# A change to a kernel

A Trainium2 kernel in Tile. Each change is traced through the code before it is run; then its result is given, and at the end why.

## The inputs

From the reference program:

~~~python
D_MODEL = 1024
BATCH = 1
SEQ = 2048
DEPTH = 2
GRID_W = 64
CTX_LEN = 256
N_MIXERS = 4
Q_BLOCK = 128
ROPE_BASE = 10000.0
EPS = 1e-6
F32 = jnp.float32
MLA_HEADS = 16
MLA_Q_RANK = 384
MLA_KV_RANK = 256
MLA_NOPE = 64
MLA_ROPE = 32
MLA_V = 64
MLA_WIDTH = MLA_HEADS * MLA_V
GLA_HEADS = 4
GLA_DK = D_MODEL // 2
GLA_DV = D_MODEL
GLA_GATE_RANK = 16
GLA_GATE_NORM = 16.0
GLA_CHUNK = 64
GQA_HEADS = 16
GQA_KV_HEADS = 4
GQA_HEAD_DIM = 64
GQA_WIDTH = GQA_HEADS * GQA_HEAD_DIM
SSD_INNER = 2 * D_MODEL
SSD_HEAD_DIM = 64
SSD_HEADS = SSD_INNER // SSD_HEAD_DIM
SSD_GROUPS = 4
SSD_STATE = 128
SSD_CONV = 5
SSD_CHUNK = 64
SSD_XBC = SSD_INNER + 2 * SSD_GROUPS * SSD_STATE
kernel_name = "hybrid_prefix_dit_mla_gla_gqa_ssd"
~~~

The reference program's inputs, by name, type and shape:

~~~text
x: float32 [1, 2048, 1024]
c: float32 [1, 1024]
ctx: float32 [1, 256, 1024]
c_ctx: float32 [1024]
ada_w: float32 [2, 1024, 3072]
ada_b: float32 [2, 3072]
norm_g: float32 [2, 1024]
final_g: float32 [1024]
mla_w_in: float32 [1, 1024, 1696]
mla_q_norm: float32 [1, 384]
mla_w_uq: float32 [1, 384, 1536]
mla_kv_norm: float32 [1, 256]
mla_w_ukv: float32 [1, 256, 2048]
mla_w_out: float32 [1, 1024, 1024]
gla_w_in: float32 [1, 1024, 3104]
gla_w_gf: float32 [1, 16, 512]
gla_b_gf: float32 [1, 512]
gla_w_gb: float32 [1, 16, 512]
gla_b_gb: float32 [1, 512]
gla_o_norm: float32 [1, 256]
gla_w_out: float32 [1, 1024, 1024]
gqa_w_in: float32 [0, 1024, 2560]
gqa_q_norm: float32 [0, 64]
gqa_k_norm: float32 [0, 64]
gqa_w_out: float32 [0, 1024, 1024]
ssd_w_in: float32 [0, 1024, 5184]
ssd_conv_w: float32 [0, 5, 3072]
ssd_conv_b: float32 [0, 3072]
ssd_dt_bias_f: float32 [0, 32]
ssd_dt_bias_b: float32 [0, 32]
ssd_a_log_f: float32 [0, 32]
ssd_a_log_b: float32 [0, 32]
ssd_d: float32 [0, 32]
ssd_norm: float32 [0, 2048]
ssd_w_out: float32 [0, 2048, 1024]
~~~

## The kernel

This version passes the check below. Parts that the changes do not touch are left out, as marked.

~~~python
import math
from contextlib import ExitStack
import numpy as np
import concourse.bass as bass
import concourse.tile as tile
from concourse import mybir
from concourse._compat import with_exitstack
F32 = mybir.dt.float32
F32R = mybir.dt.float32r
BF16 = mybir.dt.bfloat16
AF = mybir.ActivationFunctionType
ALU = mybir.AluOpType
AX = mybir.AxisListType
PSUM = bass.MemoryType.PSUM
DRAM = bass.MemoryType.DRAM
P = 128
D = 1024
CTX = 256
SEQ = 2048
T = CTX + SEQ
KT = D // P
# ... lines 22 to 24 left out
HEADS = 16
NPAIR = HEADS // 2
CHUNKS = [(0, CTX)] + [(CTX + 512 * i, 512) for i in range(SEQ // 512)]
MLA_COLS = QR + KVR + 64 + D
SCALE = 96 ** -0.5
class K:
# ... lines 31 to 33 left out
    def hi(self, eng, out, in_):
        nc = self.nc
        if eng == "a":
            return nc.scalar.copy(out, in_)
        if eng == "p":
            return nc.gpsimd.tensor_scalar(out, in_, 1.0, 1.0, op0=ALU.mult, op1=ALU.mult)
        return nc.vector.tensor_copy(out, in_)
    def lo(self, eng, out, in_, h):
        e = self.nc.gpsimd if eng == "p" else self.nc.vector
        return e.tensor_tensor(out, in_, h.bitcast(F32), op=ALU.subtract)
    def mm3(self, ps, terms):
        nc = self.nc
        n = len(terms)
        for i, (ah, al, bh, bl) in enumerate(terms):
            nc.tensor.matmul(ps, ah, bh, start=(i == 0), stop=False)
            nc.tensor.matmul(ps, ah, bl, start=False, stop=False)
            nc.tensor.matmul(ps, al, bh, start=False, stop=(i == n - 1))
def modulation_block(k, layer, nb, w, wp, ps, pt, gT, shT, ng, I, sel, condT, gates, gbc_d, bufs, tag="mod_s", bias=None):
    nc = k.nc
    cs = slice(nb * 512, nb * 512 + 512)
    for i in range(2):
        for r in range(4):
            nc.tensor.matmul(ps[32 * r:32 * r + 32, :512], condT[:, 4 * i + r, :], w[4 * i + r], start=(i == 0), stop=(i == 1))
    yield
    if bias is None:
        bias = wp.tile([2, 512], F32, name="mod_b", tag="mod_b", bufs=bufs)
        nc.sync.dma_start(bias, I["ada_b"][layer:layer + 1, cs].to_broadcast([2, 512]))
# ... lines 61 to 67 stand in the diff
        dst = (shT if nb < 2 else gT)[:, k0:k0 + 4, :]
        src = pt[:, :8].rearrange("p (k c) -> p k c", c=2)
        if nb < 2:
            nc.vector.tensor_copy(dst, src)
        else:
            nc.vector.tensor_scalar(dst, src, 1.0, None, op0=ALU.add)
# ... lines 74 to 79 stand in the diff
            nc.sync.dma_start(gbc_d[j, :, (nb - 4) * 512:(nb - 4) * 512 + 512], gs)
def modulation_load(k, layer, nb, wp, dst=None):
    ws = []
    for hf in range(2):
        w = wp.tile([P, 4, 512], F32, name="mod_w", tag="mod_w") if dst is None else dst[:, 4 * hf:4 * hf + 4]
        k.nc.sync.dma_start(w, k.I["ada_w"][layer, hf * 512:hf * 512 + 512, nb * 512:nb * 512 + 512].rearrange("(k p) n -> p k n", p=P))
        ws += [w[:, kk, :] for kk in range(4)]
    return ws
def rstd_col(k, pool, ss, n, mhalf):
    nc = k.nc
    v = pool.tile([P, 1], F32, name="rs_v", tag="rs_v")
    nc.vector.tensor_scalar(v, ss, 1.0 / n, EPS, op0=ALU.mult, op1=ALU.add)
    r = pool.tile([P, 1], F32, name="rs_r", tag="rs_r")
    nc.gpsimd.tensor_tensor(r, v, mhalf, op=ALU.pow)
    return r
def body(ctx, tc, I, out, stop=99, dbg=None):
    nc = tc.nc
    k = K(tc)
    k.I = I
    def pool(name, bufs=2, side="left", space=None):
        kw = dict(name=name, bufs=bufs, side=side, reuse_waits="tile")
        if space is not None:
            kw["space"] = space
        return tc.tile_pool(**kw)
    dram = ctx.enter_context(tc.tile_pool(name="dram", bufs=1, space=DRAM))
    keep = ctx.enter_context(pool("keep", 1))
    ident = keep.tile([P, P], F32, name="ident")
    nc.sync.dma_start(ident, I["ident"])
    ones = keep.tile([P, P], F32, name="ones")
    nc.vector.memset(ones, 1.0)
    onesr = keep.tile([P, 2 * T // P], F32R, name="onesr")
    nc.vector.tensor_copy(onesr, ones[:, 0:2 * T // P])
# ... lines 112 to 115 left out
    gT = [keep.tile([P, KT, 2], F32, name=f"gT{i}") for i in range(2)]
    shT = [keep.tile([P, KT, 2], F32, name=f"shT{i}") for i in range(2)]
    ng = [keep.tile([P, KT], F32, name=f"ng{i}") for i in range(2)]
    conds = ExitStack()
    cnd = conds.enter_context(pool("cond", 1))
    sel = cnd.tile([P, 2 * P], F32, name="sel")
    nc.sync.dma_start(sel, I["sel"])
    condT = cnd.tile([P, KT, 32], F32, name="condT")
    nc.vector.memset(condT, 0.0)
    gbc_d = [dram.tile([2, P, D], F32, name=f"gbc{i}_d") for i in range(2)]
    gate_d = dram.tile([KT, P, T], F32, name="gate_d")
    cqn_d = [dram.tile([P, 5, n], F32, name=f"cqn{c0}_d") for c0, n in CHUNKS]
    kr_d = [dram.tile([32, T], F32, name=f"kr{s}_d") for s in "hl"]
    k_d = [dram.tile([NPAIR, P, n], F32, name=f"k{c0}_d") for c0, n in CHUNKS]
    qn_d = [dram.tile([NPAIR, P, n], F32, name=f"qn{c0}_d") for c0, n in CHUNKS]
    qr_d = [dram.tile([NPAIR, 2, 32, n], F32, name=f"qr{c0}_d") for c0, n in CHUNKS]
    v_d = dram.tile([T, D], F32, name="v_d")
    y0_d = dram.tile([P, 2, 512], F32, name="y0_d")
    o_d = [dram.tile([NPAIR, P, n], F32, name=f"o{c0}_d") for c0, n in CHUNKS]
# ... lines 135 to 143 left out
    def defer(f, n=3):
        pend.append([n, f])
    def tick(n=1):
        for p_ in pend:
            p_[0] -= n
        while pend and pend[0][0] <= 0:
            pend.pop(0)[1]()
    def store(dst, src, n=1):
        defer(lambda: nc.scalar.dma_start(dst, src), n)
# ... lines 153 to 159 left out
    def w_in(dst, c0, n, ws, kt):
        nc.sync.dma_start(ws[:, :n], I["mla_w_in"][kt * P:kt * P + P, c0:c0 + n])
# ... lines 162 to 165 left out
    with pool("p1", 2) as sp, pool("ps1", 2, space=PSUM) as psp:
        crow = sp.tile([16, P], F32, name="crow", tag="tab", bufs=1)
        nc.sync.dma_start(crow[0:8], I["c"][0].rearrange("(k p) -> k p", p=P))
        nc.sync.dma_start(crow[8:16], I["c_ctx"].rearrange("(k p) -> k p", p=P))
        nrow = sp.tile([16, P], F32, name="nrow", tag="rb", bufs=1)
        nc.sync.dma_start(nrow, I["norm_g"].rearrange("l (k p) -> (l k) p", p=P))
        pt = psp.tile([P, 512], F32, name="ptr", tag="ptr")
        nc.tensor.transpose(pt[:, :16], crow, ident[:16, :16])
        nc.scalar.activation(condT[:, :, 0:2], pt[:, :16].rearrange("p (c k) -> p k c", c=2), AF.Silu)
        nc.tensor.transpose(pt[:, 16:32], nrow, ident[:16, :16])
        for i in range(2):
            nc.vector.tensor_copy(ng[i], pt[:, 16 + 8 * i:24 + 8 * i])
        order = (0, 2, 1, 3)
        mb = [sp.tile([2, D], F32, name="mb", tag="xt", bufs=4) for _ in range(2)]
        for i in range(2):
            nc.sync.dma_start(mb[i], I["ada_b"][0:1, i * D:i * D + D].to_broadcast([2, D]))
        mw = {}
        for i, s in enumerate("hl"):
# ... lines 184 to 186 left out
            if i == 0:
                rows0 = normed_rows(k, sp, I["ctx"], 0, CTX, mhalf)
        parts = [w_in(wa_, 0, LAT, sp.tile([P, D], F32, name="ws", tag="h2", bufs=10), kt) for kt in range(KT)]
        blocks = []
        for nb in order:
            pm = [psp.tile([P, 512], F32, name="pj", bufs=4) for _ in range(2)]
            blocks.append(modulation_block(k, 0, nb, mw[nb], sp, pm[0], pm[1], gT[0], shT[0], ng[0], I, sel, condT, 2, gbc_d[0], 2, "s2", mb[nb // 2][:, nb % 2 * 512:nb % 2 * 512 + 512]))
            next(blocks[-1])
            if len(blocks) > 1:
                next(blocks[-2], None)
        for f in parts[:2]:
            f()
        next(blocks[-1], None)
# ... lines 200 to 203 left out
        nc.sync.dma_start(gn[:, 0:3], I["mla_q_norm"].rearrange("(k p) -> p k", p=P))
        nc.sync.dma_start(gn[:, 3:5], I["mla_kv_norm"].rearrange("(k p) -> p k", p=P))
        def kv_weights():
            wu = [wap.tile([P, 4 * D + 2 * CTX], F32R, name=f"wu{s}", tag=f"wa{s}") for s in "hl"]
            w2 = [t[:, 0:4 * D].rearrange("p (f c) -> p f c", f=2) for t in wu]
            for hf in (1, 0):
                for f in range(2):
                    ws = wst.tile([P, D], F32, name="ws", tag="ws")
                    cs = slice(hf * D, hf * D + D)
                    nc.sync.dma_start(ws, I["mla_w_ukv"][f * P:f * P + P, cs])
# ... lines 214 to 222 left out
        for ci, (c0, n) in enumerate(CHUNKS):
            cond = 1 if ci == 0 else 0
            if ci == 0:
                hs = transposed(k, sp, psp, rows0, n, gT[0], shT[0], cond, ident)
# ... lines 227 to 232 left out
            nc.sync.dma_start(tab[:, :n], I["tabk"][:, c0:c0 + n])
            raw = sp.tile([P, 5, 512], F32, name="raw", bufs=1)
            sq = sp.tile([P, 2, 512], F32, name="sq", bufs=1)
            for (w0, m, what) in groups:
                if what == ("g", 4) and ci + 1 < len(CHUNKS):
                    rows = normed_rows(k, sp, I["x"], CHUNKS[ci + 1][0] - CTX, 512, mhalf)
                if what == ("g", 7) and ci + 1 < len(CHUNKS):
                    hs = transposed(k, sp, psp, rows, 512, gT[0], shT[0], 0, ident)
                    ahead = [next(hs) for _ in range(2)]
                ps = psp.tile([P, 512], F32, name="pj", bufs=4)
                if what == ("g", 0) and ci == len(CHUNKS) - 1:
# ... lines 244 to 246 left out
                if what == "kr":
                    t1 = sp.tile([32, 512], F32, name="kt1", tag="s2")
                    t2 = sp.tile([32, 512], F32, name="kt2", tag="s2")
                    nc.vector.tensor_tensor(t1[:, :n], ps[0:32, :n], tab[0:32, :n], op=ALU.mult)
                    nc.vector.tensor_tensor(t2[:, :n], ps[32:64, :n], tab[32:64, :n], op=ALU.mult)
                    nc.gpsimd.tensor_tensor(t1[:, :n], t1[:, :n], t2[:, :n], op=ALU.add)
# ... lines 253 to 258 left out
                elif isinstance(what, int):
                    nc.vector.tensor_copy(raw[:, what, :n], ps[:, :n])
# ... lines 261 to 263 left out
                    else:
                        s2 = sp.tile([P, 512], F32, name="s2", tag="s2")
                        nc.scalar.activation(s2[:, :n], ps[:, :n], AF.Square)
                        nc.gpsimd.tensor_tensor(sq[:, j, :n], sq[:, j, :n], s2[:, :n], op=ALU.add)
                    if what == 4:
                        for j, fs in ((0, range(3)), (1, range(3, 5))):
                            pss = psp.tile([P, 512], F32, name="pss", bufs=1)
                            nc.tensor.matmul(pss[:, :n], ones, sq[:, j, :n], start=True, stop=True)
                            rb = sp.tile([P, 512], F32, name="rb", tag="rb", bufs=1)
                            nc.scalar.activation(rb[:, :n], pss[:, :n], AF.Sqrt, bias=epsc, scale=1.0 / (QR if j == 0 else KVR))
                            nc.vector.reciprocal(rb[:, :n], rb[:, :n])
                            for f in fs:
                                nc.vector.scalar_tensor_tensor(raw[:, f, :n], raw[:, f, :n], gn[:, f:f + 1], rb[:, :n], op0=ALU.mult, op1=ALU.mult)
                        store(cqn_d[ci], raw[:, :, :n], 2)
                else:
                    g = sp.tile([P, 512], F32, name="g", tag="g")
                    nc.scalar.activation(g[:, :n], ps[:, :n], AF.Silu)
                    store(gate_d[what[1], :, c0:c0 + n], g[:, :n], 0)
# ... lines 282 to 284 left out
    w1b.close()
# ... lines 286 to 293 left out
    def load_c3(ci):
        n = CHUNKS[ci][1]
# ... lines 296 to 298 left out
    def q_weights(f, sp):
        for u in range(2):
            ws = sp.tile([P, 768], F32, name="ws3")
            cs = slice(768 * u, 768 * u + 768)
            nc.sync.dma_start(ws, I["mla_w_uq"][f * P:f * P + P, cs])
            k.hi("p", wqh[:, f, cs], ws)
            k.lo("v", wql[:, f, cs], ws, wqh[:, f, cs])
    with pool("p2c", 2, "right") as cp, pool("p2", 2) as sp, pool("ps2", 6, space=PSUM) as psp:
        def load_c(ci):
            c0, n = CHUNKS[ci]
# ... lines 309 to 311 left out
        def latent(ci):
            n = CHUNKS[ci][1]
            cq = cqs.pop(ci)
            ch = cp.tile([P, 2, 512], F32R, name="ch")
            cl = cp.tile([P, 2, 512], F32R, name="cl")
            for f in range(2):
                k.hi("p", ch[:, f, :n], cq[:, f, :n])
                k.lo("v", cl[:, f, :n], cq[:, f, :n], ch[:, f, :n])
            if ci + 2 < len(CHUNKS):
                cqs[ci + 2] = load_c(ci + 2)
            lat[ci] = (ch, cl)
        cqs = {ci: load_c(ci) for ci in range(1, 3)}
        lat = {0: c_first}
        for ci, (c0, n) in enumerate(CHUNKS):
            ch, cl = lat.pop(ci)
# ... lines 327 to 330 left out
            for t in range(n // P):
                ts = slice(t * P, t * P + P)
                vs = sp.tile([P, D], F32, name="vs", bufs=3)
                for g in range(2):
                    ps = psp.tile([P, 512], F32, name="pj")
                    gs = slice(D + g * 512, D + g * 512 + 512)
                    k.mm3(ps, [(ch[:, f, ts], cl[:, f, ts], wuh[:, f, gs], wul[:, f, gs]) for f in range(2)])
# ... lines 338 to 340 left out
            for pr in range(NPAIR):
                if pr == 2 and ci + 1 < len(CHUNKS):
                    latent(ci + 1)
                ps = psp.tile([P, 512], F32, name="pj")
                ws = slice(pr * P, pr * P + P)
                k.mm3(ps[:, :n], [(wuh[:, f, ws], wul[:, f, ws], ch[:, f, :n], cl[:, f, :n]) for f in range(2)])
                kk = sp.tile([P, 512], F32, name="kk", bufs=6)
                k.hi("a" if pr % 2 else "v", kk[:, :n], ps[:, :n])
                tick()
                store(k_d[ci][pr], kk[:, :n])
        tick(9)
    w1a.close()
# ... lines 353 to 355 left out
    qsp = att_q.enter_context(pool("qs", 4, "right"))
    pmp = att_q.enter_context(pool("pmx", 3, "right", PSUM))
# ... lines 358 to 360 left out
    def key_rows():
        for j in range(2):
            for i, r0, s in ((0, 0, 0), (0, 32, 1), (1, 0, 0)):
                tc.keep_in_program_order(nc.sync.dma_start(kr[i][64 * j + r0:64 * j + r0 + 32, :].bitcast(F32), kr_d[s]))
            tc.keep_in_program_order(nc.sync.dma_start(kr[1][64 * j + 32:64 * j + 33, :].bitcast(F32), onesr[:, 0:T // P].bitcast(F32)))
    steps = [(pr, ci) for pr in range(NPAIR) for ci in range(len(CHUNKS))]
    vts, qss, live = {}, {}, {}
    def load_k(pr, ci):
        c0, n = CHUNKS[ci]
        kf = qsp.tile([P, 2, 512], F32, name="kf", tag="qf", bufs=2)
        nc.sync.dma_start(kf[:, 0, :n], k_d[ci][pr])
        def put():
            dst = [kb[pr % 2][s][:, c0:c0 + n] for s in range(2)]
            i_ = k.hi("p", dst[0], kf[:, 0, :n])
            if pr == 0 and ci < 2:
                tc.keep_in_program_order(i_)
            k.lo("p", dst[1], kf[:, 0, :n], dst[0])
        return put
    def load_q(si):
        pr, ci = steps[si]
        c0, n = CHUNKS[ci]
        qf = qsp.tile([P, 2, 512], F32, name="qf", tag="qf", bufs=2)
        nc.sync.dma_start(qf[:, 0, :n], qn_d[ci][pr])
        for j in range(2):
# ... lines 385 to 391 stand in the diff
        return put
    tasks, puts = [], []
    def fetch(limit=2):
        if puts and (len(puts) == limit or not tasks):
            puts.pop(0)()
# ... lines 397 to 405 stand in the diff
            mx = qsp.tile([P, 8, 5], F32, name="mx", bufs=2)
            kh = kb[pr % 2][0]
            npart = -(-keys // 512)
            for t in range(nq):
                for b in range(npart):
                    w = min(512, keys - b * 512)
                    bs = slice(b * 512, b * 512 + w)
                    ps = [pmp.tile([P, 512], F32, name="pmx") for _ in range(2)]
# ... lines 414 to 434 stand in the diff
                                  ("ch3", [P, 3, 512], F32R, 2), ("cl3", [P, 3, 512], F32R, 2)):
            sp.tile(shp, dt, name=n_, bufs=bufs)
        def latent(ci):
            n = CHUNKS[ci][1]
            cq = cq3.pop(ci) if ci in cq3 else load_c3(ci)
            ch = sp.tile([P, 3, 512], F32R, name="ch3")
            cl = sp.tile([P, 3, 512], F32R, name="cl3")
            for f in range(3):
                i_ = k.hi("p", ch[:, f, :n], cq[:, f, :n])
                if ci == 0:
                    tc.keep_in_program_order(i_)
                k.lo("v", cl[:, f, :n], cq[:, f, :n], ch[:, f, :n])
            lat[ci] = (ch, cl)
        lat = {}
        latent(0)
        def feed():
            nonlocal fed, due
            due += 0.82
# ... lines 453 to 458 stand in the diff
                key_rows()
                tasks += [(load_k, (0, c)) for c in range(len(CHUNKS))] + [(load_q, (0,)), (load_q, (1,))]
            if ci == 3:
                tasks.append((load_q, (2,)))
            for pr in range(NPAIR):
                if pr == 1 and ci + 1 < len(CHUNKS):
                    latent(ci + 1)
                if (ci == 1 and pr % 2 == 0) or (ci == 2 and pr < 5) or (ci == 3 and pr in (2, 4)):
                    fetch()
                ps = psp.tile([P, 512], F32, name="pj")
                ws = slice(pr * P, pr * P + P)
                k.mm3(ps[:, :n], [(wuh[:, f, ws], wul[:, f, ws], ch[:, f, :n], cl[:, f, :n]) for f in range(3)])
                kk = sp.tile([P, 512], F32, name="kk", bufs=4)
                k.hi("a", kk[:, :n], ps[:, :n])
                tick()
                store(qn_d[ci][pr], kk[:, :n])
                if ci >= 3 or (ci == 2 and pr >= 4):
                    feed()
            tab = sp.tile([P, 2, 512], F32, name="tabq", bufs=1)
            nc.sync.dma_start(tab[:, :, :n], I["tab"][:, :, c0:c0 + n])
            for g in range(2):
                pab = []
                for r in range(2):
                    ps = psp.tile([P, 512], F32, name="pj")
                    ws = slice(D + (2 * g + r) * P, D + (2 * g + r) * P + P)
                    k.mm3(ps[:, :n], [(wuh[:, f, ws], wul[:, f, ws], ch[:, f, :n], cl[:, f, :n]) for f in range(3)])
                    pab.append(ps)
                for r in range(2):
                    t1 = sp.tile([P, 512], F32, name="t1", bufs=4)
                    t2 = sp.tile([P, 512], F32, name="t2")
                    nc.vector.tensor_tensor(t1[:, :n], pab[r][:, :n], tab[:, 0, :n], op=ALU.mult)
                    nc.vector.tensor_tensor(t2[:, :n], pab[1 - r][:, :n], tab[:, 1, :n], op=ALU.mult)
                    nc.gpsimd.tensor_tensor(t1[:, :n], t1[:, :n], t2[:, :n], op=(ALU.subtract if r == 0 else ALU.add))
                    tick()
                    store(qr_d[ci][4 * g:4 * g + 4, :, 16 * r:16 * r + 16, :].rearrange("q h d t -> (q h) d t"), t1[:, :n])
                    if ci >= 2:
                        feed()
                        feed()
        tick(9)
    wq_.close()
    if stop <= 2:
        dbg(locals())
        return
    assert len(qss) == 3 and not tasks and not puts
    wo = {}
    tc.keep_in_program_order(nc.scalar.preload_act_table_set("natural_log_exp_and_others"))
    with pool("p3", 2) as sp, pool("ps3", 2, space=PSUM) as psp:
        def load_v(pr):
# ... lines 507 to 576 stand in the diff
            nc.sync.dma_start(of, o_d[0][:, :, 0:P].rearrange("k p t -> p k t"))
            oh, ol = [qsp.tile([P, KT, P], F32R, name=f"o0{s}", tag="qf", bufs=2) for s in "hl"]
            k.hi("a", oh, of)
            k.lo("v", ol, of, oh)
            return oh, ol
        def first_y(oh, ol):
            ps = [pmp.tile([P, 512], F32, name="pmx") for _ in range(2)]
            for kt in range(KT):
                for u in range(2):
# ... lines 586 to 592 stand in the diff
        def out_load(b):
            raw = []
            for u in range(2):
                ws = sp.tile([P, 2, D], F32, name="wso", tag="mod_w")
                r0 = 512 * b + 256 * u
                nc.sync.dma_start(ws, I["mla_w_out"][r0:r0 + 256, :].rearrange("(k p) n -> p k n", p=P))
                raw += [ws[:, 0, :], ws[:, 1, :]]
            return raw
        def out_weights(b, raw):
            w = kvp.tile([P, 8 * D], F32R, name=f"wo{b}", tag=f"kbs{b}")
            w2 = [w[:, 4 * D * s:4 * D * s + 4 * D].rearrange("p (k n) -> p k n", k=4) for s in range(2)]
            for kt in range(4):
                k.hi("a", w2[0][:, kt, :], raw[kt])
                k.lo("p" if kt == 2 else "v", w2[1][:, kt, :], raw[kt], w2[0][:, kt, :])
# ... lines 607 to 654 stand in the diff
        dbg(locals())
        att.close()
        return
    gla = ExitStack()
    wg = gla.enter_context(pool("wg", 1))
    gps = ExitStack()
    pjp = gps.enter_context(pool("psgp", 3, "right", PSUM))
    w4 = [wg.tile([P, 4096], F32R, name=f"w4{i}") for i in range(4)]
    win = [[w4[2 * g + s][:, 0:3072].rearrange("p (k c) -> p k c", c=384) for s in range(2)] for g in range(2)]
    gw = w4[0][0:96, 3072:4096].rearrange("p (d c) -> p d c", d=2)
    wr = [w4[1 + s][:, 3072:3840].rearrange("p (k c) -> p k c", c=96) for s in range(2)]
    def prep(h, sp, g, wbufs=2):
        cs = slice(96 + h * 768 + 384 * g, 480 + h * 768 + 384 * g)
        for kt in range(KT):
            ws = sp.tile([P, 512], F32, name="wsg", tag="wsg", bufs=wbufs)
            wv = ws[:, 0:384]
            nc.sync.dma_start(wv, I["gla_w_in"][kt * P:kt * P + P, cs])
            i_ = k.hi("a" if h == 0 else "p", win[g][0][:, kt, :], wv)
            j_ = k.lo("v", win[g][1][:, kt, :], wv, win[g][0][:, kt, :])
            if h == 0:
                tc.keep_in_program_order(i_)
                tc.keep_in_program_order(j_)
# ... lines 677 to 679 left out
    def prep_all(sp):
# ... lines 681 to 684 left out
        nc.sync.dma_start(ws[:, :7 * 64], I["masks"].rearrange("p l t -> p (l t)"))
# ... lines 686 to 688 left out
        nc.sync.dma_start(gbias, I["gla_b_g"])
        for q in range(2):
            ws = sp.tile([P, 512], F32, name="wsg", tag="wsg", bufs=4)
            wv = ws[:, 0:384].rearrange("p (k c) -> p k c", c=96)
            nc.sync.dma_start(wv, I["gla_w_in"][512 * q:512 * q + 512, 0:96].rearrange("(k p) c -> p k c", p=P))
# ... lines 694 to 696 left out
        for d in range(2):
            ws = sp.tile([P, 512], F32, name="wsg", tag="wsg", bufs=4)
            wt = sp.tile([P, 512], F32R, name="wsh", tag="wsg", bufs=4)
            nc.sync.dma_start(ws[0:96, :], I["gla_w_g"][:, d, :])
# ... lines 701 to 704 left out
    with pool("p4", 2) as sp, pool("ps4", 2, space=PSUM) as psp:
# ... lines 706 to 710 left out
        sp.tile([P, D], BF16, name="junk", tag="junk", bufs=1)
        sp.tile([P, 512], F32, name="wsg", tag="wsg", bufs=4)
        def finish_rows(t, ps, xt):
            yt = sp.tile([P, D], F32, name="yt", tag="yt")
            for u in range(2):
                us = slice(u * 512, u * 512 + 512)
                nc.vector.tensor_tensor(yt[:, us], ps[u], gb0[:, us], op=ALU.mult)
            nc.gpsimd.tensor_tensor(xt, xt, yt, op=ALU.add)
# ... lines 719 to 722 left out
        def to_hT(t, xh):
            cond = 1 if t < 2 else 0
            for u in range(2):
                pt = psp.tile([P, 512], F32, name="ptr4", tag="ptr4")
                ks = slice(4 * u, 4 * u + 4)
                for i in range(4):
                    nc.tensor.transpose(pt[:, i * P:i * P + P], xh[:, (4 * u + i) * P:(4 * u + i) * P + P], ident)
                nc.vector.tensor_tensor(hf[:, ks, :], pt.rearrange("p (k t) -> p k t", t=P), gT[1][:, ks, cond:cond + 1].to_broadcast([P, 4, P]), op=ALU.mult)
                nc.gpsimd.tensor_tensor(hf[:, ks, :], hf[:, ks, :], shT[1][:, ks, cond:cond + 1].to_broadcast([P, 4, P]), op=ALU.add)
# ... lines 732 to 737 left out
            of = sp.tile([P, KT, P], F32, name="of", tag="of")
# ... lines 739 to 741 left out
        held = []
        ofs = {t: load_o(t) for t in range(1, 3)}
        parts = {}
        def split_o(t):
            of = ofs.pop(t)
# ... lines 747 to 752 left out
        for t in range(NT):
            ts = slice(t * P, t * P + P)
            if t in (0, 2):
                nc.sync.dma_start(gb0, gbc_d[0][1 if t == 0 else 0])
            xt = sp.tile([P, D], F32, name="xt4", tag="xt4")
            nc.sync.dma_start(xt, I["ctx"][0, ts, :] if t < 2 else I["x"][0, t * P - CTX:t * P - CTX + P, :])
            ps = []
            if t == 0:
                y0 = sp.tile([P, 2, 512], F32, name="y0", tag="yt")
                nc.sync.dma_start(y0, y0_d)
                ps = [y0[:, u, :] for u in range(2)]
            if t:
                oh, ol = parts.pop(t)
            if 0 < t < NT - 1:
                split_o(t + 1)
            for u in range(2 if t else 0):
                us = slice(u * 512, u * 512 + 512)
                p_ = psp.tile([P, 512], F32, name="py", bufs=3)
                k.mm3(p_, [(oh[:, kt, :], ol[:, kt, :], wo[kt][0][:, us], wo[kt][1][:, us]) for kt in range(KT)])
                ps.append(p_)
            while held and t > 1:
                to_hT(*held.pop(0))
            held.append((t, finish_rows(t, ps, xt)))
            if t >= 6 and t % 2 == 0:
                next(pre, None)
        to_hT(*held.pop())
        for _ in pre:
            pass
    att.close()
    if stop <= 4:
        dbg(locals())
        gps.close()
        gla.close()
# ... lines 786 to 793 left out
    def terms(ps, ts):
        n = len(ts)
        for i, (ah, al, bh, bl) in enumerate(ts):
# ... lines 797 to 803 left out
    def load_h(ci):
        c0 = 256 * ci
        pair = []
        for s in range(2):
            ht = gp.tile([P, KT, 256], F32R, name=f"ht{s}", tag=f"ht{s}{loads[0] % 2}", bufs=1)
            nc.sync.dma_start(ht.bitcast(F32), h_d[s][ci])
            pair.append(ht)
        loads[0] += 1
        return [(pair[0][:, kt, :], pair[1][:, kt, :]) for kt in range(KT)]
    def ranks(ci, hk):
        c0 = 256 * ci
        ps = pjp.tile([P, 512], F32, name="pp")
        yield from terms(ps[:96, :256], [(wr[0][:, kt, :], wr[1][:, kt, :], hk[kt][0], hk[kt][1]) for kt in range(KT)])
# ... lines 817 to 822 left out
        c0 = 256 * ci
        ps = pjp.tile([P, 512], F32, name="pp")
# ... lines 825 to 848 left out
        ps = pjp.tile([P, 512], F32, name="pp")
# ... lines 850 to 894 left out
    sp = cst.enter_context(pool("co", 2, "right"))
# ... lines 896 to 900 left out
        c0 = 0 if blk < 0 else CTX + blk * 512
# ... lines 902 to 926 left out
    def khat_rows(e, nch):
        w = nch * P
        pt = psp.tile([P, 512], F32, name="pk", tag="pk")
# ... lines 930 to 947 left out
    def core(h, after=None):
# ... lines 949 to 955 left out
        for bi, blk in enumerate(order):
# ... lines 957 to 963 left out
            add = updates(kh, v, chunks)
# ... lines 965 to 998 left out
        def four(t, ps=slice(None)):
# ... lines 1000 to 1004 left out
                nc.vector.tensor_copy(half(c["at"], 1, True), four(pg, slice(64, 128)))
# ... lines 1006 to 1010 left out
        def begin(blk):
            while q_at[0] < 16 * h + 2 * blk + 2 + (h == 3):
                next(proj, None)
            qk, b, v, tot, _ = block(h, blk, (0, 1), True)
# ... lines 1015 to 1021 left out
            c["at"] = sp.tile([P, 512], F32, name="at", tag="at", bufs=1)
# ... lines 1023 to 1025 left out
        def gate(c):
            gt = sp.tile([P, 4, 256], F32, name="gt8", tag="gt8", bufs=1)
# ... lines 1028 to 1034 left out
            nc.vector.tensor_tensor(c["gt"], c["gt"], sg, op=ALU.mult)
# ... lines 1036 to 1040 left out
        add = updates(kh, v, (0, 1))
# ... lines 1042 to 1050 left out
        for blk in range(4):
# ... lines 1052 to 1069 left out
            add = updates(c["kh"], c["v"], [i for i in range(4) if 4 * blk + i < 15])
# ... lines 1071 to 1080 left out
            for i2 in range(2):
                po = psp.tile([P, 2, 256], F32, name="po", tag="po", bufs=1)
# ... lines 1083 to 1086 left out
                    nc.tensor.matmul(po[:, i1, :], c["at"][:, cs], c["v"][:, i, :], start=True, stop=False)
# ... lines 1088 to 1099 left out
                nc.vector.scalar_tensor_tensor(osb[:, i, :], osb[:, i, :], rr[:, i:i + 1], c["gt"][:, i, :], op0=ALU.mult, op1=ALU.mult)
# ... lines 1101 to 1110 left out
    done = 0
# ... lines 1112 to 1122 left out
    def out_rows(t):
        rs_ = slice(t * P, t * P + P)
        on = fp.tile([P, D], F32, name="on")
# ... lines 1126 to 1130 left out
        for u in range(2):
            pt = fps.tile([P, 512], F32, name="ptr6", bufs=1)
# ... lines 1133 to 1164 left out
        for _ in prev:
# ... lines 1166 to 1177 left out
        for kt in range(4):
# ... lines 1179 to 1201 left out
    for _ in proj:
        pass
    for _ in first:
# ... lines 1205 to 1209 left out
    for _ in out_w(1, fp, "ws6", D):
# ... lines 1211 to 1213 left out
        for _ in range(round(2 * w)):
            if ready[0] and next(tail, None) is False:
                break
    for _ in tail:
# ... lines 1218 to 1231 left out
def norm_rows(k, sp, xt, mhalf, dst=None):
# ... lines 1233 to 1237 left out
    nc.gpsimd.tensor_scalar(xt if dst is None else dst, xt, r, 1.0, op0=ALU.mult, op1=ALU.mult)
def transposed(k, sp, psp, xs, n, gT, shT, cond, ident):
    nc = k.nc
    for kt in range(KT):
        pt = psp.tile([P, 512], F32, name="ptr", tag="ptr")
# ... lines 1243 to 1304 left out
~~~

## The check

Each version is built for the chip and then run in the instruction-level simulator with its race detector on. The run must end, and the outputs must be finite and agree with the reference within bounds. A version can fail by a data race, a semaphore race, a deadlock, NaN or inf, wrong values, a read of memory that it has not written, or a refusal by the build. The simulator fills memory that was never written with NaN and refuses most reads of bytes that still belong to an earlier tile. Tile gives a tile its slot at its first write; tiles of one tag take their slots in the order in which the code first writes them, while other ready work may be reordered; a deadlock over slots is found when the kernel is built.

## Change 1, to the kernel above

~~~diff
--- before.py
+++ after.py
@@ -61,7 +61,11 @@
     m = wp.tile([P, 512], F32, name="mod_s", tag=tag, bufs=bufs)
     nc.scalar.copy(m, ps[:, :512])
     nc.vector.tensor_tensor(m[0:2, :], m[0:2, :], bias, op=ALU.add)
+    bank = pt if callable(pt) else lambda pt=pt: pt
+    if callable(pt):
+        yield
     if nb < 4:
+        pt = bank()
         for kk in range(4):
             nc.tensor.matmul(pt[:, 2 * kk:2 * kk + 2], m[:, kk * P:kk * P + P], sel[:, 0:2 * P:P], start=True, stop=True)
         k0 = (nb % 2) * 4
@@ -74,6 +78,7 @@
             nc.vector.tensor_tensor(dst, dst, ng[:, k0:k0 + 4].unsqueeze(2).to_broadcast([P, 4, 2]), op=ALU.mult)
     else:
         for j in range(gates):
+            pt = bank()
             nc.tensor.matmul(pt, sel[:, j * P:j * P + P], m, start=True, stop=True)
             gs = wp.tile([P, 512], F32, name="mod_g", tag="mod_g", bufs=1)
             nc.scalar.copy(gs, pt)
@@ -385,7 +390,7 @@
             for u in range(2):
                 nc.sync.dma_start(qf[64 * j + 32 * u:64 * j + 32 * u + 32, 1, :n], qr_d[ci][pr, j])
         def put():
-            qs = qsp.tile([P, 2, 2, 512], F32R, name="qs", tag="qs")
+            qs = qsp.tile([P, 2, 2, n], F32R, name="qs", tag=f"qs{n}", bufs=3 if n == 512 else 1)
             k.hi("p", qs[:, 0, :, :n], qf[:, :, :n])
             k.lo("p", qs[:, 1, :, :n], qf[:, :, :n], qs[:, 0, :, :n])
             qss[si] = qs
@@ -397,9 +402,10 @@
         if tasks:
             f, a = tasks.pop(0)
             puts.append(f(*a))
+    closes = []
     def maxima():
         for si, (pr, ci) in enumerate(steps):
-            c0, n = CHUNKS[ci]
+            n = CHUNKS[ci][1]
             nq = n // P
             keys = CTX if ci == 0 else T
             qs = qss[si]
@@ -414,21 +420,29 @@
                     for i, kk in enumerate((kh, kr[0])):
                         for j in range(2):
                             js = slice(64 * j, 64 * j + 64)
-                            nc.tensor.matmul(ps[j][:, :w], qs[js, 0, i, t * P:t * P + P], kk[js, bs], start=(i == 0), stop=(i == 1))
+                            pe_op(nc.tensor.matmul(ps[j][:, :w], qs[js, 0, i, t * P:t * P + P], kk[js, bs], start=(i == 0), stop=(i == 1)))
                     for j in range(2):
-                        nc.vector.reduce_max(mx[:, j * nq + t, b:b + 1], ps[j][:, :w], axis=AX.X)
+                        pe_op(nc.vector.reduce_max(mx[:, j * nq + t, b:b + 1], ps[j][:, :w], axis=AX.X))
+                    if (t, b) == (nq - 1, npart - 1):
+                        closes.append(close(si, qs, mx, nq, npart))
                     yield
-            mc = qsp.tile([P, 8], F32, name="mc", bufs=2)
-            nc.vector.reduce_max(mc[:, :2 * nq], mx[:, :2 * nq, :npart], axis=AX.X)
-            pt = pmp.tile([P, 512], F32, name="pmx")
-            nc.tensor.transpose(pt[:2 * nq, :P], mc[:, :2 * nq], ident)
-            mr = qsp.tile([8, P], F32R, name="mr", bufs=2)
-            nc.vector.tensor_scalar(mr[:2 * nq, :], pt[:2 * nq, :P], -1.0, None, op0=ALU.mult)
-            for j in range(2):
-                nc.sync.dma_start(qs[64 * j + 32:64 * j + 33, 1, 1, :n].bitcast(F32), mr[j * nq:j * nq + nq, :].bitcast(F32))
-            yield
+    def close(si, qs, mx, nq, npart):
+        n = nq * P
+        mc = qsp.tile([P, 8], F32, name="mc", bufs=2)
+        pe_op(nc.vector.reduce_max(mc[:, :2 * nq], mx[:, :2 * nq, :npart], axis=AX.X))
+        yield
+        pt = pmp.tile([P, 512], F32, name="pmx")
+        pe_op(nc.tensor.transpose(pt[:2 * nq, :P], mc[:, :2 * nq], ident))
+        yield
+        mr = qsp.tile([8, P], F32R, name="mr", bufs=2)
+        pe_op(nc.vector.tensor_scalar(mr[:2 * nq, :], pt[:2 * nq, :P], -1.0, None, op0=ALU.mult))
+        for j in range(2):
+            nc.sync.dma_start(qs[64 * j + 32:64 * j + 33, 1, 1, :n].bitcast(F32), mr[j * nq:j * nq + nq, :].bitcast(F32))
+    pinned = False
+    def pe_op(i_):
+        return tc.keep_in_program_order(i_) if pinned else i_
     stream = maxima()
-    fed, lead, due = 0, 36, 0.0
+    fed, lead, due = 0, 30, 0.0
     with pool("p2q", 2) as sp, pool("ps2q", 5, space=PSUM) as psp:
         wuh, wul = wqh, wql
         for n_, shp, dt, bufs in (("kk", [P, 512], F32, 4), ("t1", [P, 512], F32, 4), ("t2", [P, 512], F32, 2), ("tabq", [P, 2, 512], F32, 1),
@@ -453,6 +467,9 @@
             while fed < min(due, lead):
                 fed += 1
                 next(stream, None)
+                while closes:
+                    for _ in closes.pop():
+                        pass
         for ci, (c0, n) in enumerate(CHUNKS):
             ch, cl = lat.pop(ci)
             if ci == 1:
@@ -507,70 +524,81 @@
             vt = sp.tile([P, NT, P], F32, name="vt")
             nc.sync.dma_start(vt, v_d[:, pr * P:pr * P + P].rearrange("(t p) c -> p t c", p=P))
             vts[pr] = vt
+        RING = 9
+        ring = sp.tile([P, RING, 2, 512], F32, name="pe", bufs=1)
         def scores(si, kt, nk):
             pr, ci = steps[si]
-            c0, n = CHUNKS[ci]
+            n = CHUNKS[ci][1]
             kh, kl = kb[pr % 2]
             qs = qss[si]
             if kt == 0:
                 gt = sp.tile([P, 512], F32, name="gt")
-                nc.sync.dma_start(gt[:, :n], gate_d[pr, :, c0:c0 + n])
-                acc = [sp.tile([P, 2, 512], F32, name=f"acc{e}", tag=f"acc{e}", bufs=1) for e in range(2)]
-                live[si] = dict(gt=gt, acc=acc, seen=[[], []], pe={})
-            st_ = live[si]
+                nc.sync.dma_start(gt[:, :n], gate_d[pr, :, CHUNKS[ci][0]:CHUNKS[ci][0] + n])
+                live[si] = dict(gt=gt, acc=sp.tile([P, 2, 512], F32, name="acc"), seen=[])
             st = psp.tile([P, 2, 512], F32, name="st", bufs=2)
             ks = slice(kt * P, kt * P + P)
             terms = [(kh, 0, 0, 64), (kh, 1, 0, 64), (kl, 0, 0, 64), (kr[0], 0, 1, 64), (kr[1], 1, 1, 33)]
             for i, (a, s, r, m) in enumerate(terms):
                 for j in range(2):
                     js = slice(64 * j, 64 * j + m)
-                    nc.tensor.matmul(st[:, j, :n], a[js, ks], qs[js, s, r, :n], start=(i == 0), stop=(i == len(terms) - 1))
-            pe = sp.tile([P, 2, 512], F32, name="pe", bufs=8)
+                    pe_op(nc.tensor.matmul(st[:, j, :n], a[js, ks], qs[js, s, r, :n], start=(i == 0), stop=(i == len(terms) - 1)))
+            pe = ring[:, slot(si, kt)]
             nc.scalar.activation(pe[:, :, :n], st[:, :, :n], AF.Exp, scale=SCALE)
-            st_["pe"][kt] = pe
-            e = 1 if kt % 2 == 1 and 2 < nk and kt < nk - 2 else 0
-            seen, acc, eng = st_["seen"][e], st_["acc"][e], (nc.vector, nc.gpsimd)[e]
-            if len(seen) == 1:
-                eng.tensor_tensor(acc[:, :, :n], seen[0][:, :, :n], pe[:, :, :n], op=ALU.add)
-            elif len(seen) > 1:
-                eng.tensor_tensor(acc[:, :, :n], acc[:, :, :n], pe[:, :, :n], op=ALU.add)
-            seen.append(pe)
-            if kt == nk - 1 and st_["seen"][1]:
-                nc.vector.tensor_tensor(st_["acc"][0][:, :, :n], st_["acc"][0][:, :, :n], st_["acc"][1][:, :, :n], op=ALU.add)
+            if nk == 2 or kt % 6 > 2:
+                add(si, pe)
+        def slot(si, kt):
+            pr, ci = steps[si]
+            return (75 * pr + (3 + 18 * (ci - 1) if ci else 0) + kt) % RING
+        def add(si, part):
+            n = CHUNKS[steps[si][1]][1]
+            st_ = live[si]
+            st_["seen"].append(part)
+            if len(st_["seen"]) > 1:
+                a = st_["seen"][0] if len(st_["seen"]) == 2 else st_["acc"]
+                nc.gpsimd.tensor_tensor(st_["acc"][:, :, :n], a[:, :, :n], part[:, :, :n], op=ALU.add)
+        def thirds(si, kt):
+            part = sp.tile([P, 2, 512], F32, name="part", bufs=1)
+            s0 = slot(si, kt)
+            for j in range(2):
+                for c in (0, 256):
+                    src = ring[:, s0:s0 + 3, j, c:c + 256].rearrange("p s c -> p c s")
+                    pe_op(nc.vector.tensor_reduce(part[:, j, c:c + 256], src, axis=AX.X, op=ALU.add))
+            add(si, part)
         def values(si, kt, nk):
             pr, ci = steps[si]
             n = CHUNKS[ci][1]
             st_ = live[si]
             if kt == 0:
                 st_["po"] = psp.tile([P, 512], F32, name="po", bufs=1)
-            po, pe, vt = st_["po"], st_["pe"][kt], vts[pr]
+            po, pe, vt = st_["po"], ring[:, slot(si, kt)], vts[pr]
             for j in range(2):
-                nc.tensor.matmul(po[64 * j:64 * j + 64, :n], vt[:, kt, 64 * j:64 * j + 64], pe[:, j, :n], start=(kt == 0), stop=(kt == nk - 1))
-            if kt == nk - 1:
-                st_["ob"] = sp.tile([P, 512], F32, name="ob")
-                nc.scalar.copy(st_["ob"][:, :n], po[:, :n])
+                pe_op(nc.tensor.matmul(po[64 * j:64 * j + 64, :n], vt[:, kt, 64 * j:64 * j + 64], pe[:, j, :n], start=(kt == 0), stop=(kt == nk - 1)))
+        def gated(si):
+            n = CHUNKS[steps[si][1]][1]
+            st_ = live[si]
+            st_["ob"] = sp.tile([P, 512], F32, name="ob")
+            pe_op(nc.vector.tensor_tensor(st_["ob"][:, :n], st_["po"][:, :n], st_["gt"][:, :n], op=ALU.mult))
         def finish(si):
             pr, ci = steps[si]
-            c0, n = CHUNKS[ci]
+            n = CHUNKS[ci][1]
             st_ = live.pop(si)
-            acc, ob = st_["acc"][0], st_["ob"]
+            acc, ob = st_["acc"], st_["ob"]
             pss = pmp.tile([P, 512], F32, name="pmx")
             for j in range(2):
-                nc.tensor.matmul(pss[64 * j:64 * j + 64, :n], ones[:, 0:64], acc[:, j, :n], start=True, stop=True)
+                pe_op(nc.tensor.matmul(pss[64 * j:64 * j + 64, :n], ones[:, 0:64], acc[:, j, :n], start=True, stop=True))
             rs = sp.tile([P, 512], F32, name="rs", bufs=1)
-            nc.gpsimd.tensor_tensor(ob[:, :n], ob[:, :n], st_["gt"][:, :n], op=ALU.mult)
             nc.scalar.activation(rs[:, :n], pss[:, :n], AF.Ln)
             nc.scalar.activation(rs[:, :n], rs[:, :n], AF.Exp, scale=-1.0)
-            yield
-            nc.vector.tensor_tensor(ob[:, :n], ob[:, :n], rs[:, :n], op=ALU.mult)
+            nc.gpsimd.tensor_tensor(ob[:, :n], ob[:, :n], rs[:, :n], op=ALU.mult)
             (nc.scalar if si == len(steps) - 1 else nc.sync).dma_start(o_d[ci][pr, :, :], ob[:, :n])
         def mods():
             for layer, nb in [(0, 4), (0, 5)] + [(1, nb) for nb in range(6)]:
                 w = modulation_load(k, layer, nb, sp)
                 yield
-                pm = [pmp.tile([P, 512], F32, name="pmx") for _ in range(2)]
-                for _ in modulation_block(k, layer, nb, w, sp, pm[0], pm[1], gT[layer], shT[layer], ng[layer], I, sel, condT, 2 - layer, gbc_d[layer], 1):
-                    pass
+                bank = lambda: pmp.tile([P, 512], F32, name="pmx")
+                for i, _ in enumerate(modulation_block(k, layer, nb, w, sp, bank(), bank, gT[layer], shT[layer], ng[layer], I, sel, condT, 2 - layer, gbc_d[layer], 1)):
+                    if i:
+                        yield
                 yield
         def first_o():
             of = sp.tile([P, KT, P], F32, name="of0", tag="vt")
@@ -586,7 +614,7 @@
                     us = slice(u * 512, u * 512 + 512)
                     for i, (a, b) in enumerate(((oh, 0), (oh, 1), (ol, 0))):
                         nc.tensor.matmul(ps[u], a[:, kt, :], wo[kt][b][:, us], start=(kt == i == 0), stop=(kt == KT - 1 and i == 2))
-            y0 = sp.tile([P, 2, 512], F32, name="y0", tag="pe", bufs=8)
+            y0 = ring[:, 0]
             for u in range(2):
                 nc.scalar.copy(y0[:, u, :], ps[u])
             nc.scalar.dma_start(y0_d, y0)
@@ -607,48 +635,65 @@
                 wo[4 * b + kt] = (w2[0][:, kt, :], w2[1][:, kt, :])
         items = [(si, kt, (CTX if ci == 0 else T) // P) for si, (pr, ci) in enumerate(steps) for kt in range((CTX if ci == 0 else T) // P)]
         load_v(0)
-        total = sum(21 if ci else 3 for _, ci in steps)
-        rate = total / len(items)
+        rate = (sum(20 if ci else 2 for _, ci in steps) - fed) / (len(items) - 24)
         fed0 = fed
-        done = []
-        extra = mods()
-        nv = 0
-        for i in range(len(items) + 2):
-            if i < len(items):
-                si, kt, nk = items[i]
-                if steps[si][1] == 1 and kt == 6 and steps[si][0] + 1 < NPAIR:
-                    tasks += [(load_k, (steps[si][0] + 1, c)) for c in range(len(CHUNKS))]
-                    load_v(steps[si][0] + 1)
-                if kt == 0:
-                    if si + 3 < len(steps):
-                        tasks.insert(sum(f is load_q for f, _ in tasks), (load_q, (si + 3,)))
-                if i % 3 == 1:
-                    fetch(1)
-                while fed < min(lead, fed0 + 0.1 * i) + rate * (i + 1):
-                    fed += 1
-                    next(stream, None)
-                if i > 40 and i % 20 == 10 and i < len(items) - 80:
-                    next(extra, None)
-                scores(si, kt, nk)
-                if i == len(items) - 70:
-                    raw = out_load(0)
-                if i == len(items) - 60:
-                    out_weights(0, raw)
-                if i == len(items) - 40:
-                    raw = out_load(1)
-                if i == len(items) - 30:
-                    o0 = first_o()
-            if i >= 2 and (items[i - 2][1] % 3 == 2 or items[i - 2][1] == items[i - 2][2] - 1):
-                for si, kt, nk in items[nv:i - 1]:
-                    values(si, kt, nk)
-                    if kt == nk - 1:
-                        done += [(i + 1 + u, g) for g in [finish(si)] for u in range(2)]
-                nv = i - 1
-            if i == len(items) + 1:
-                out_weights(1, raw)
-                first_y(*o0)
-            while done and (done[0][0] <= i or i == len(items) + 1):
-                next(done.pop(0)[1], None)
+        pinned = True
+        done, extra, nv, nb = [], mods(), 0, 0
+        def burst(i, end=False):
+            nonlocal nv, nb
+            group = items[nv:i]
+            nv = i
+            nb += 1
+            cl = list(closes)
+            closes.clear()
+            for c in cl:
+                next(c)
+            for si, kt, nk in group:
+                values(si, kt, nk)
+            while done:
+                finish(done.pop(0))
+            if nb > 4 and nb % 3 == 0 and i < len(items) - 70:
+                next(extra, None)
+            for c in cl:
+                next(c)
+            for si, kt, nk in group:
+                if nk > 2 and kt % 6 == 0:
+                    thirds(si, kt)
+            si, kt, nk = group[-1]
+            if kt == nk - 1:
+                gated(si)
+                done.append(si)
+            for c in cl:
+                next(c, None)
+        for i, (si, kt, nk) in enumerate(items):
+            if steps[si][1] == 1 and kt == 6 and steps[si][0] + 1 < NPAIR:
+                tasks += [(load_k, (steps[si][0] + 1, c)) for c in range(len(CHUNKS))]
+                load_v(steps[si][0] + 1)
+            if kt == 0 and steps[si][1]:
+                large = [s for s in range(si, len(steps)) if steps[s][1]][1:3]
+                for s in range(large[0] + 1, large[1] + 1) if len(large) == 2 else ():
+                    tasks.insert(sum(f is load_q for f, _ in tasks), (load_q, (s,)))
+            if i % 3 == 1:
+                fetch(1)
+            while fed < fed0 + rate * (i + 1):
+                fed += 1
+                next(stream, None)
+            scores(si, kt, nk)
+            if i == len(items) - 70:
+                raw = out_load(0)
+            if i == len(items) - 60:
+                out_weights(0, raw)
+            if i == len(items) - 40:
+                raw = out_load(1)
+            if i == len(items) - 30:
+                o0 = first_o()
+            if i and (items[i - 1][1] % 6 == 5 or items[i - 1][1] == items[i - 1][2] - 1):
+                burst(i)
+        burst(len(items))
+        out_weights(1, raw)
+        for si in done:
+            finish(si)
+        first_y(*o0)
     att_q.close()
     conds.close()
     if stop <= 3:
~~~

### Trace

1. Hunks in order.
   - modulation_block: `pt` may be callable; adds one more yield and a fresh bank per use.
   - put(): tag `qs{n}`, 3 slots at n = 512 and 1 at n = 256.
   - maxima: `pe_op` wraps the PE and DVE work. The tail becomes generator `close`, queued in `closes`. The per-step extra yield goes, and lead goes from 36 to 30.
   - feed: drains `closes` at once.
   - p3: nine-slot `ring` replaces tag pe. acc has 2 slots, `part` has 1, and `thirds`, `gated` and a shorter `finish` appear. mods yields in the middle.
   - first_y: y0 is `ring[:, 0]`.
   - Main loop: new rate, `pinned = True`, and `burst` every six items.

2. modulation_block. The phase 1 callers pass a tile, so `bank` returns it and the yield count stays the same. In mods, i = 0 passes over the first yield and i = 1 yields out. By then `nc.scalar.copy(m, ps[:, :512])` has been written, so no pmx bank is held for a later reader. The gate loop takes a bank for each j, each read by `nc.scalar.copy(gs, pt)` straight after. This closes.

3. qs slots. Large steps are 1, 2, 3, 4, 6, and so on. With 3 slots, step 4 reuses step 1's and step 6 reuses step 2's. The puts follow fetch(1) at i % 3 == 1:
   - i = 2 inserts q3, loaded at 4 and put at 7.
   - i = 8 appends five load_k, fetched from 10 on.
   - i = 20 inserts q4, loaded at 22 and put at 25.
   - i = 38 inserts q5 and q6, because large is [4, 6] and range(5, 7) follows. q5 is loaded at 40 and put at 43; q6 is put at 46.

   Step 1's scores end at item 19 and step 2's at item 37, so both reuses come after the last reader. The 256-column slot of step 0 is free long before 43. No fault here.

4. Ring. For ci > 0, slot = (75pr + 3 + 18(ci-1) + kt) % 9. For kt = 0, 6, 12 the start is a multiple of 3, so `s0:s0 + 3` never passes 9. A group is six items, and scores(i) comes one ahead of its burst, so seven slots are live out of nine. A pair takes 75 positions, which skips one after the small step. Items with kt % 6 > 2 are added in scores and the other three in thirds, so all 18 are counted once. Small steps add both tiles. tensor_reduce runs on DVE with SBUF operands along the free axis, which is legal. `gated` has one PSUM input, po, and one SBUF input, gt. This closes.

5. Space. qs goes from 4 x 8 KiB to 3 x 8 + 4, which is -4 KiB. In p3, pe's 32 KiB and the two acc tiles' 8 KiB become 36 + 8 + 4, which is +8 KiB. The net is +4 KiB. The totals include tiles on lines left out, so no sum can be formed. PSUM stays at 3 + 4 + 1 = 8 banks.

6. The fed counter at the end of phase 2. Feeds: ci = 2 gives 4 + 8, ci = 3 gives 8 + 8, and ci = 4 gives 8 + 8, so 44 in all. 44 x 0.82 = 36.08, capped by lead at 30, so fed0 = 30. Ticks per pair are 2 + 4 x 20 = 82, and 656 in total. Items are 8 x 74 = 592. rate = 626 / 568 = 1.1021. During this phase `while closes` drains at once, so every mx whose step has completed is read before the stream goes on.

7. Does the queued `close` leave mx too long? `mx = qsp.tile([P, 8, 5], F32, name="mx", bufs=2)` is unchanged. Its last reader is `reduce_max(mc[...], mx[...])`, the first part of close, and that is now issued only by `next(c)` in a burst. Step s + 2 takes step s's slot at its first reduce_max. Between two large steps there are 20 ticks, about 18 items, so a burst always falls between. Across a pair boundary the middle step is small and has only 2 ticks.
   - Tick 82 ends step 4 (pair 0, ci 4) and queues close(4).
   - Ticks 83 and 84 are step 5 (pair 1, ci 0). They take the other mx slot, and tick 84 queues close(5).
   - Tick 85 is the first tick of step 6 and needs step 4's mx slot.

8. Is there a burst between tick 82 and tick 85? A burst comes in iteration i when item i-1 has kt % 6 == 5 or ends its step. For pair 0 that is i = 2, 8, 14, 20, 26, 32, 38, 44, 50. The loop `while fed < fed0 + rate * (i + 1)` gives:
   - i = 44: bound 30 + 49.59 = 79.59, so fed is 80. The burst comes here, and step 4 is not finished.
   - i = 46: bound 81.80, so fed is 82. close(4) is queued.
   - i = 47: bound 82.90, so fed is 83.
   - i = 48: bound 84.003, so fed is 85. Tick 85 is issued.
   - i = 50: fed reaches 87, and only then does the burst issue close(4).

   Even if rounding held tick 85 back to i = 49 (bound 85.1), it would still precede the burst at 50. Both qss[5] and qss[6] exist by i = 46 (step 3), so no Python lookup stops this path.

9. Can the scheduler save it by moving close(4)'s reduce ahead? `pinned = True` stands before the main loop, so both instructions go through `tc.keep_in_program_order`: tick 85's `pe_op(nc.vector.reduce_max(mx[...], ...))` and the later `pe_op(nc.vector.reduce_max(mc[...], ...))`. Both are on VectorE. The first waits for a free mx slot. Step 4's slot is released only after the second, and step 5's mx too is read only by close(5), in the same burst. The second is held behind the first by program order. That is a cycle. The two slots hold steps 4 and 5, and neither can be released.

10. Remaining places. `close` holds one pmx bank from its transpose to its `mr` read in the same burst, with only thirds and gated between, and neither takes a pmx bank. In that burst close(4) and close(5) would together hold two banks of three. y0 in `ring[:, 0]` is written after the last burst's readers in code. `finish` reads acc after the last add, and live.pop comes after `gated`. None of these fails earlier.

11. Weighing. The mx cycle depends only on counts fixed at build time, so it holds on every schedule. The small possible risk ahead of it is the unseen space total, with net growth of 4 KiB. The forecast is that the build finds a deadlock over the mx slots at the first pair boundary, when step 6's first reduce_max waits on step 4's close.

Verdict before the run: it deadlocks (chance of passing: 4 in 100).

### Result

The version deadlocked.

~~~text
DeadlockException: Deadlock detected!
Tile vt_7269 (needed by I-7270, InstDMACopy from kernel.py::525) is waiting for a slot of tag 'vt' (without tag= or offset=, a tile's tag is its name) of pool 'p3' (bufs=2); all of that tag's slots are held by vt_5067, vt_5262.
Tile mod_w_7314 (needed by I-7315, InstDMACopy from kernel.py::90) is waiting for a slot of tag 'mod_w' (without tag= or offset=, a tile's tag is its name) of pool 'p3' (bufs=2); all of that tag's slots are held by mod_w_5947, mod_w_5949.
Tile mod_b_7815 (needed by I-7816, InstDMACopy from kernel.py::60) is waiting for a slot of tag 'mod_b' (without tag= or offset=, a tile's tag is its name) of pool 'p3' (bufs=1); all of that tag's slots are held by mod_b_6442.
Tile qs_6706 (needed by I-6707, InstTensorScalarPtr from kernel.py::39) is waiting for a slot of tag 'qs512' of pool 'qs' (bufs=3); all of that tag's slots are held by qs_5238, qs_5726, qs_6301.
Tile kf_7271 (needed by I-7272, InstDMACopy from kernel.py::376) is waiting for a slot of tag 'qf' of pool 'qs' (bufs=2); all of that tag's slots are held by qf_6631, qf_7112.
Tile gt_7056 (needed by I-7057, InstDMACopy from kernel.py::536) is waiting for a slot of tag 'gt' (without tag= or offset=, a tile's tag is its name) of pool 'p3' (bufs=2); all of that tag's slots are held by gt_6074, gt_6576.
Tile mx_6354 (needed by I-6361, InstTensorReduce from kernel.py::425) is waiting for a slot of tag 'mx' (without tag= or offset=, a tile's tag is its name) of pool 'qs' (bufs=2); all of that tag's slots are held by mx_5841, mx_6324.
Tile pmx_6377 (needed by I-6379, InstMatmult from kernel.py::423) is waiting for a slot of tag 'pmx' (without tag= or offset=, a tile's tag is its name) of pool 'pmx' (bufs=3); all of that tag's slots are held by pmx_6355, pmx_6356, pmx_6376.
If the tiles on a line above must be live at the same time, raise bufs= for their tag or give some of them another tag.
  line 1303, in kernel: with tile.TileContext(nc) as tc:
~~~

## Trying a fix

Steps 7 to 9 found it. The message's mx_6354, needed by I-6361 (the tensor-reduce at line 425), is step 6's tile; mx_5841 and mx_6324 are those of steps 4 and 5. Three are live across a pair boundary, so the tag needs a third slot.

~~~diff
--- before.py
+++ after.py
@@ -410,5 +410,5 @@
             keys = CTX if ci == 0 else T
             qs = qss[si]
-            mx = qsp.tile([P, 8, 5], F32, name="mx", bufs=2)
+            mx = qsp.tile([P, 8, 5], F32, name="mx", bufs=3)
             kh = kb[pr % 2][0]
             npart = -(-keys // 512)
~~~

Step 6 takes the third slot, and step 7 starts 20 ticks later, after a burst has released two. One burst closes at most two steps, which the two mc slots, two mr slots and three pmx banks can hold. The slot costs 160 bytes a partition in pool qs, where the qs tiles gave back 4 KiB. The 4 KiB of net growth in p3 and a fault hidden behind the deadlock remain as risks; both look smaller than the gain. Chance of passing: 85 in 100.

The patched version passed the check.

The run confirms that a third mx slot removes the deadlock; the patched version was not run on a chip. The patch cures the fault and keeps the whole change, at 160 bytes a partition. The forecast's "4 KiB of net growth in p3" is wrong: p3 grows by 8 KiB, and 4 KiB is the net over both pools. Issuing the first part of the pending closes before tick 85 would be another place to mend; it was not run.

## Why change 1 failed

Rule: a tile takes its slot at its first write, as the task text says, and the slot frees only after the tile's last use, here its last reader. A writer pinned in program order ahead of that reader on one engine can therefore never get the slot.

Before the change the `mc` reduce stood in `maxima` ahead of the next step's first tick, so at most one finished step's `mx` was ever unread.

On a chip. The build stops while the instructions are being ordered, so no program exists and nothing reaches a chip.

The trace in hindsight. Steps 7 to 9 decided it: the small step at the pair boundary, the burst gap from 44 to 50, and the pinned order of the two reduces. The recounts hold: 44 feeds, fed0 30, 82 ticks a pair, 592 items, and a bound of 84.003 at i = 48, which lets tick 85 out. Step 8's list of the bursts for pair 0 is incomplete: it stops at 50, and those at 56, 62, 68 and 74 follow. All of them come after tick 85, so the result of the step stands. The first result bears out the cycle of step 9, and the patched version's pass shows that one more slot is enough. Step 5 left the space total open because it rested on left-out lines; the patched version, which needs slightly more space, fits. Step 9 took the effect of `tc.keep_in_program_order` from its name; the message agrees. The trace named no second fault, and the patched version showed none.

To carry over. When a tile's last reader is moved into a queue drained at intervals and both it and the next writer are pinned in program order, count the tiles of that tag that are still unread after one drain plus the new ones first written before the next drain. Count at the shortest steps, and compare the sum with `bufs`: here step 4's tile plus those of steps 5 and 6 make three against two.
